# A change to a kernel

A Trainium2 kernel in raw Bass. Each change is traced through the code before it is run; then its result is given, and at the end why.

## The inputs

From the reference program:

~~~python
D_MODEL = 1024
BATCH = 1
SEQ = 256
DEPTH = 1
DEC_BATCH = 1
DEC_SEQ = 1024
PAST_LEN = 256
GRID_W = 64
EPS = 1e-6
D_FOURIER = 256
N_FOURIER_GROUPS = 4
D_FOURIER_GROUP = D_FOURIER // N_FOURIER_GROUPS
D_CONV = 256
CONV_WIDTH = 31
D_MLSTM = 512
N_HEADS_M = 4
HEAD_DIM_M = D_MLSTM // N_HEADS_M
N_DIRS = 2
CHUNK = 128
N_GATES = 2 * N_DIRS * N_HEADS_M
D_MIX = D_FOURIER + D_CONV + D_MLSTM
D_IN_PROJ = D_FOURIER + 2 * D_CONV + 4 * D_MLSTM + N_GATES
N_EXPERTS = 16
N_EXPERT_GROUPS = 4
EXPERTS_PER_GROUP = N_EXPERTS // N_EXPERT_GROUPS
TOP_K = 2
D_EXPERT = 256
N_MOD = 6
kernel_name = 'hybrid_fnet_conformer_mlstm_moe_diffusion_step'
~~~

The reference program's inputs, by name, type and shape:

~~~text
x_prompt: float32 [1, 256, 1024]
x_sample: float32 [1, 1024, 1024]
state_C: float32 [1, 1, 2, 4, 128, 128]
state_n: float32 [1, 1, 2, 4, 128]
state_m: float32 [1, 1, 2, 4]
c: float32 [1, 1024]
c_ctx: float32 [1024]
w_ada: float32 [1, 1024, 6144]
b_ada: float32 [1, 6144]
norm1_g: float32 [1, 1024]
norm2_g: float32 [1, 1024]
w_in: float32 [1, 1024, 2832]
w_fnet: float32 [1, 256, 256]
w_dw: float32 [1, 31, 256]
b_dw: float32 [1, 256]
conv_ln_g: float32 [1, 256]
conv_ln_b: float32 [1, 256]
w_pw: float32 [1, 256, 256]
b_gate: float32 [1, 16]
g_mh: float32 [1, 512]
w_out: float32 [1, 1024, 1024]
w_router: float32 [1024, 16]
b_router: float32 [16]
w_exp_gate: float32 [1, 16, 1024, 256]
w_exp_up: float32 [1, 16, 1024, 256]
w_exp_down: float32 [1, 16, 256, 1024]
final_g: float32 [1024]
~~~

## The kernel

This version passes the check below. Parts that the changes do not touch are left out, as marked.

~~~python
import numpy as np
import concourse.bass as bass
from concourse import mybir
from contextlib import ExitStack
F32 = mybir.dt.float32
F32R = mybir.dt.float32r
I32 = mybir.dt.int32
BF16 = mybir.dt.bfloat16
U32 = mybir.dt.uint32
ALU = mybir.AluOpType
ACT = mybir.ActivationFunctionType
AX = mybir.AxisListType
P = 128
D = 1024
KD = D // P
TP, TS = 256, 1024
T = TP + TS
NT = T // P
PT_TILES = TP // P
HT = T // 2
HTILES = NT // 2
GW = HT // 2
NH, HD = 4, 128
NE, NGRP, EPG = 16, 4, 4
FE = 256
TAPS, PAD = 31, 15
EPS = 1e-6
GRID_W = 64
NCH = 23
XA, CA, GT, QQ, KK, OO = 0, 2, 4, 6, 10, 14
NSLOT = 18
NADA = 48
ADA_FIRST = 16
ROWG = 36
# ... lines 35 to 40 left out
def program(nc, a, o):
# ... lines 42 to 53 left out
    RA = sbuf("RA", [P, 8 * T])
    RS = sbuf("RS", [P, 4 * D])
    RB = sbuf("RB", [P, NSLOT * T])
    RC = sbuf("RC", [P, NT * NH * (HD + 1)])
    RW = sbuf("RW", [P, 4 * D])
    RE = sbuf("RE", [P, 3 * T])
# ... lines 60 to 70 left out
    gvec = sbuf("gvec", [ROWG, 3])
# ... lines 72 to 77 left out
    dec = sbuf("dec", [P, 2, NH, NT])
    small = sbuf("small", [ROWG, 4, NT])
# ... lines 80 to 82 left out
    PT = RB[:, :].rearrange("p (h s t) -> p h s t", h=2, s=NSLOT)
    vaug = RC[:, :].rearrange("p (t h e) -> p t h e", t=NT, h=NH)
    raw = RW[:, :].rearrange("p (r k n) -> p r k n", r=4, k=KD)
    LI = RE[0:ROWG, 0:T]
    LF = RE[0:ROWG, T:2 * T]
    fbuf = RE[:, 2 * T:3 * T].rearrange("p (b t) -> p b t", b=2)
    def xtile(t):
        h, i = divmod(t, HTILES)
        base = (h * NSLOT + (10 if h == 0 else 0)) * HT + i * D
        return RB[:, base:base + D]
    def xntile(t):
        h, i = divmod(t, HTILES)
        base = (h * NSLOT + (0 if h == 0 else 8)) * HT + i * D
        return RB[:, base:base + D]
    ADA_ORDER = (0, 1, 2, 3, 8, 9, 10, 11, 4, 5, 6, 7, 12, 13, 14, 15)
    ADA_HOME = ((RW, 2), (RW, 3), (RA, 0), (RA, 1), (RA, 2), (RA, 5), (RA, 6), (RA, 7),
                (RA, 3), (RA, 4), (RA, 8), (RA, 9), (RC, 0), (RC, 1), (RC, 2), (RC, 3))
# ... lines 100 to 103 left out
    possel = RB[0:16, 8 * HT:8 * HT + D].rearrange("r (i p) -> r i p", p=P)
    posb = (NSLOT + 16) * HT
    postab = RB[0:16, posb:posb + 512]
    poscol = RB[:, posb + 512:posb + 1024]
    SPAN0 = HT - TP
    HEAD = SPAN0 - PAD
    va = HTILES * NH * (HD + 1)
    uhead = RC[:, va:va + 2 * (PAD + SPAN0)].rearrange("p (j t) -> p j t", j=2)
    ub = (NSLOT + OO) * HT
    urest = RB[:, ub:ub + 2 * (3 * PAD + HT)].rearrange("p (j t) -> p j t", j=2)
    psum = ctx.enter_context(nc.psum_tensor("psum", [P, 8, 512], F32))
    row1 = RE[:, 0:ADA_FIRST * P]
    MROWS = [(64, 0, 0, 14), (96, 0, 14, 28), (64, 14, 28, 32)]
    ROWS64, ROWS96 = 18 * P, 14 * P
    def modrow(b):
# ... lines 119 to 131 stand in the diff
    ctp = RS[:, 1792:2816].rearrange("p (t v k) -> p t v k", t=2, v=2)
    sq = RS[:, 2816:2816 + 2 * HT].rearrange("p (j t) -> p j t", j=2)
    cts = RW[:, :].rearrange("p (r v k) -> p r v k", r=4, v=2)
    alt = sbuf("alt", [P, 1])
    ones1 = sbuf("ones1", [P, 1])
    Hd = RA[:, :].rearrange("p (d t e) -> p d t e", d=2, t=NT)
# ... lines 138 to 147 left out
    def wout(k):
        reg = RS if k < 4 else RC
        return reg[:, (k % 4) * D:(k % 4 + 1) * D]
    g2row = RC[:, 4 * D:5 * D]
    A2 = RW[:, 0:2 * D].rearrange("p (s c) -> p s c", s=2)
    B2 = RW[:, 2 * D:4 * D].rearrange("p (s c) -> p s c", s=2)
    rb = (NSLOT + 10) * HT
    ga1 = RB[:, rb:rb + 2 * D].rearrange("p (s c) -> p s c", s=2)
    ga2 = RB[:, rb + 2 * D:rb + 4 * D].rearrange("p (s c) -> p s c", s=2)
    fg = RB[:, rb + 4 * D:rb + 5 * D]
    NX = 2
    xr = RB[:, 10 * HT:10 * HT + NX * D].rearrange("p (b c) -> p b c", b=NX)
    x1 = RA[:, :].rearrange("p (t c) -> p t c", t=NT)
    h2 = RE[:, 0:2 * D].rearrange("p (b c) -> p b c", b=2)
    h2T = [RB[:, GT * HT:GT * HT + D].rearrange("p (k t) -> p k t", k=KD),
           RB[:, (NSLOT + GT) * HT:(NSLOT + GT) * HT + D].rearrange("p (k t) -> p k t", k=KD)]
# ... lines 164 to 208 left out
    mrow_out = sem("mrow_out")
# ... lines 210 to 248 left out
    zero_out = sem("zero_out")
# ... lines 250 to 272 left out
    cm_ps = sem("cm_ps")
    cm_ev = sem("cm_ev")
    vtr_ps = sem("vtr_ps")
    v_ok = sem("v_ok")
    gates_ev = sem("gates_ev")
# ... lines 278 to 280 left out
    u_ok = sem("u_ok")
    conv = sem("conv")
# ... lines 283 to 291 left out
    cen_ok = sem("cen_ok")
# ... lines 293 to 300 left out
    gstep = sem("gstep")
    gact = sem("gact")
    gout = sem("gout")
    gm_out = sem("gm_out")
    gtr_ps = sem("gtr_ps")
    gcol_ok = sem("gcol_ok")
    wcol_ok = sem("wcol_ok")
    dec_in = sem("dec_in")
    dec_ok = sem("dec_ok")
    st_in = sem("st_in")
# ... lines 311 to 333 left out
    out_done = sem("out_done")
    gm_dram = nc.dram_tensor("gm_scratch", (2, NH, T), F32, kind="Internal").ap()
    dec_dram = nc.dram_tensor("dec_scratch", (2, NH, NT), F32, kind="Internal").ap()
    UNITS = []
    for i in range(TS // P):
        UNITS += [(2, 0, PT_TILES + i), (3, 1, NT - 1 - i)]
        if i < PT_TILES:
            UNITS += [(0, 0, i), (1, 1, PT_TILES - 1 - i)]
# ... lines 342 to 345 left out
    TILE_Q = {t: q for q, (_, t) in enumerate(DONE)}
    def due(n, lag):
        last = n == NU - 1
        return [q for q, (m, _) in enumerate(DONE) if m + lag == n or (last and m + lag > n)]
    def tile_cols(t):
        h, i = divmod(t, HTILES)
        return h, slice(i * P, (i + 1) * P)
# ... lines 353 to 355 left out
    CONV_ALL = 2 * TAPS + 2 * TAPS + 4 * TAPS
    FN = []
    for q, (n, dst) in enumerate((
            (TP, [(0, TP, 0, 0)]),
            (512, [(0, SPAN0, 0, TP), (SPAN0, 512, 1, 0)]),
            (1, [(0, 1, 1, 512 - SPAN0)]),
            (511, [(0, 511, 1, 513 - SPAN0)]))):
        for j in range(2):
            FN.append(((2 * q + j) % 4, n, dst))
    GBANK = (0, 1, 4, 5)
# ... lines 366 to 371 stand in the diff
        place[r] += n
        return reg[:, place[r] - n:place[r]]
    NTE = NT * NE
# ... lines 375 to 380 left out
    free0 = 10 * HT + NX * D
    pairs_a = [RB[:, free0 + i * 4 * NE * BATCH:free0 + (i + 1) * 4 * NE * BATCH] for i in range(2)]
# ... lines 383 to 390 left out
    assert place[0] <= 3 * T and place[1] <= 4 * D and place[2] <= 4 * D
    block = ctx.enter_context(nc.Block())
    @block.sync
    def _(sp):
# ... lines 395 to 398 left out
        for h in range(2):
            n0 = h * NCH
# ... lines 401 to 416 left out
            if h == 0:
                for t in range(HTILES, NT):
                    sp.dma_start(xtile(t), a["x_sample"][(t - PT_TILES) * P:(t - PT_TILES + 1) * P, :]).then_inc(x_in[t], 16)
# ... lines 420 to 422 left out
            else:
                start = 0
            with sp.Fori(start, 7) as i:
# ... lines 426 to 433 stand in the diff
                    if h == 1:
                        load_ada(i * 2 + (ADA_FIRST + 28 + j), 2 + j, i * 2 + (ADA_FIRST + 28 + j - 1))
        sp.wait_ge(cm_ps, 2 * NCH)
# ... lines 437 to 441 left out
        for q in range(2):
            for n, p0 in ((ROWS64, 64), (ROWS96, 96)):
                src = a["b_ada64"] if p0 == 64 else a["b_ada96"]
                sp.dma_start(RA[p0 + q:p0 + q + 1, 4 * T:4 * T + n], src.rearrange("(a n) -> a n", a=1)).then_inc(pos_in, 16)
        sp.wait_ge(wlo_ok, 2 * NCH)
# ... lines 447 to 452 left out
        for b in range(3):
            sp.dma_start(modrow_dram[:, MROWS[b][2] * P:MROWS[b][3] * P], modrow(b)).then_inc(mrow_out, 16)
        sp.wait_ge(conv, 2 * TAPS)
# ... lines 456 to 470 stand in the diff
            sp.dma_start(Cst[:, 2 + d, :, HD:E1], a["state_n"][d].rearrange("h (d a) -> d h a", a=1),
                         allow_slow_non_contiguous=True).then_inc(st_in, 16)
        sp.wait_ge(ct_used, TS // P)
        for n, (c, d, t) in enumerate(UNITS):
            if n >= 2:
                sp.wait_ge(e_ok, NH * (n - 1))
            sp.dma_start(nmb[:, n % 2], gm_dram[d][:, t * P:(t + 1) * P].partition_broadcast(P)).then_inc(nmb_in[n % 2], 16)
# ... lines 478 to 482 left out
        for c in range(2):
            last = max(n for n in range(NU) if UNITS[n][0] == c)
            sp.wait_ge(c_ok, NH * (last + 1))
            sp.dma_start(o[2][0, 0, c].rearrange("h d e -> d h e"), Cst[:, c, :, 0:HD]).then_inc(out_done, 16)
            sp.dma_start(o[3][0, 0, c].rearrange("h (d a) -> d h a", a=1), Cst[:, c, :, HD:E1],
                         allow_slow_non_contiguous=True).then_inc(out_done, 16)
# ... lines 489 to 491 left out
        sp.dma_start(g2row, a["norm2_g"].partition_broadcast(P)).then_inc(rows_b, 16)
        sp.wait_ge(mrow_out, 48)
        for q in range(2):
            sp.dma_start(A2[:, q], modrow_dram[q, 2 * D:3 * D].partition_broadcast(P)).then_inc(rows_b, 16)
            sp.dma_start(B2[:, q], modrow_dram[q, D:2 * D].partition_broadcast(P)).then_inc(rows_b, 16)
        for q in range(2):
            sp.dma_start(ga1[:, q], modrow_dram[q, 0:D].partition_broadcast(P)).then_inc(rows_b, 16)
        def load_x(t):
            src = a["x_prompt"][t * P:(t + 1) * P] if t < PT_TILES else xs_dram[(t - PT_TILES) * P:(t - PT_TILES + 1) * P]
# ... lines 501 to 513 left out
        for q in range(2):
            sp.dma_start(ga2[:, q], modrow_dram[q, 3 * D:4 * D].partition_broadcast(P)).then_inc(rows_b, 16)
        sp.dma_start(fg, a["final_g"].partition_broadcast(P)).then_inc(rows_b, 16)
# ... lines 517 to 543 left out
        sp.wait_ge(out_done, 16 * 6)
# ... lines 545 to 551 left out
    def _(gp):
        nc.gpsimd.memset(ident[:, :], 0.0).then_inc(ident_ok, 1)
        gp.wait_ge(ident_ok, 1)
        gp.affine_select(out=ident[:, :], in_=ident[:, :], compare_op=ALU.not_equal, fill=1.0, base=0,
# ... lines 556 to 558 left out
        nc.gpsimd.memset(RC[:, 4 * D:5 * D], 0.0).then_inc(ident_ok, 1)
# ... lines 560 to 563 left out
        gp.wait_ge(const_ok, 3)
        gp.affine_select(out=maskf[:, :], in_=maskf[:, :], compare_op=ALU.is_ge, fill=NEG, base=0,
                         pattern=[[1, P]], channel_multiplier=-1).then_inc(const_ok, 1)
        gp.affine_select(out=maskb[:, :], in_=maskb[:, :], compare_op=ALU.is_ge, fill=NEG, base=0,
                         pattern=[[-1, P]], channel_multiplier=1).then_inc(const_ok, 1)
        gp.wait_ge(ident_ok, 4)
        for t in range(NT):
            gp.wait_ge(ss_ok, t + 1)
            nc.gpsimd.tensor_scalar(ss[:, 1, t:t + 1], ss[:, 0, t:t + 1], 1.0 / D, EPS, ALU.mult, ALU.add)\
                .then_inc(rstd_ok, 1)
            gp.wait_ge(rstd_ok, 2 * t + 1)
# ... lines 575 to 579 left out
        def head_rms(q):
            t = DONE[q][1]
            gp.wait_ge(hsq_ok, NH * (q + 1))
            nc.gpsimd.tensor_scalar(hss[:, 1, t], hss[:, 0, t], 1.0 / HD, EPS, ALU.mult, ALU.add).then_inc(hrs_ok, 1)
            gp.wait_ge(hrs_ok, 2 * q + 1)
# ... lines 585 to 590 stand in the diff
        gp.wait_ge(mrow_ok, 2)
        gp.wait_ge(zero_out, 16)
        nc.gpsimd.memset(vaug[:, :, :, HD], 1.0).then_inc(ones_ok, 1)
        gp.wait_ge(gtr_ps, 4)
        gp.wait_ge(mrow_out, 48)
        nc.gpsimd.memset(Cst[:, 0:2], 0.0).then_inc(ones_ok, 1)
        for n, (c, d, t) in enumerate(UNITS):
            gp.wait_ge(den_ok, 3 * (n + 1))
            if n == 0:
                gp.wait_ge(fn_ps, FN_ALL)
            nc.gpsimd.tensor_tensor(Hd[:, d, t].rearrange("p (h e) -> p h e", h=NH), numb[:, :, 0:HD],
                                    dens[:, 2, :].unsqueeze(2).broadcast_to([P, NH, HD]), ALU.mult).then_inc(h_ok, 1)
            for q in due(n, 0):
                gp.wait_ge(h_ok, n + 1)
# ... lines 605 to 607 left out
        gp.wait_ge(var_ps, 2)
        nc.gpsimd.memset(onesd[:, :], 1.0).then_inc(const_ok, 1)
        gp.wait_ge(conv, 2 * TAPS)
        nc.gpsimd.memset(upper, 1.0).then_inc(tab_ok, 1)
        gp.wait_ge(tab_ok, 1)
        gp.affine_select(out=upper, in_=upper, compare_op=ALU.is_ge, fill=0.0, base=-1,
                         pattern=[[1, P]], channel_multiplier=-1).then_inc(tab_ok, 1)
        def root(n, col):
            gp.wait_ge(ss_ok, n)
            nc.gpsimd.tensor_scalar(ss[:, 1, col:col + 1], ss[:, 0, col:col + 1], 1.0 / D, EPS, ALU.mult, ALU.add).then_inc(rstd_ok, 1)
            gp.wait_ge(rstd_ok, 2 * n - 1)
# ... lines 619 to 624 left out
        gp.wait_ge(route_ok, 2)
        for b in range(2):
            gp.wait_ge(h2_out[b], 16 * (NT // 2))
        for r in range(2):
            nc.gpsimd.tensor_copy(idxc[:, r], idxU[:, r:r + 1]).then_inc(idx_ok, 1)
        for r in range(2):
            gp.wait_ge(idx_ok, r + 1)
            fetch(r)
        gp.wait_ge(xg_full[0], 16)
        nc.gpsimd.tensor_copy(idxc[:, 0], idxU[:, 2:3]).then_inc(idx_ok, 1)
        def add_rows(r, n, following):
            gp.wait_ge(yb_ok, n + 2)
            if not isinstance(n, int) or n > 0:
                gp.wait_ge(added, n * 16)
            gp.wait_ge(idxs_ok, n + 1)
# ... lines 640 to 642 left out
        gp.wait_ge(route_ok, 4)
        gp.wait_ge(x1_out, 16 * NT)
        nc.gpsimd.tensor_copy(idxsc[:, 0], idxS[:, 0:1]).then_inc(idxs_ok, 1)
        pairs = gp.value_load(tripm[0:1, 1:2], min_val=1, max_val=NBLK // 2 - 3)
        def refill(i, j):
            gp.wait_ge(xt_ps, i * 2 + (j + 1))
            gp.wait_ge(idx_ok, i * 2 + (3 + j))
            gp.wait_ge(xg_full[1 - j], i * 16 + 16 * (j + 1))
# ... lines 651 to 668 left out
    def _(act):
# ... lines 670 to 683 left out
        act.dma_start(gvec[:, :], a["gvec"]).then_inc(pos_in, 16)
# ... lines 685 to 693 left out
        def squares_of_input(t):
            if t < PT_TILES:
                act.wait_ge(x_in[t], 16)
            else:
                act.wait_ge(x_pos, 2 * (t - PT_TILES + 1))
# ... lines 699 to 703 left out
        def position_rows(s):
            act.wait_ge(posr_ps, s + 1)
            nc.scalar.activation(xntile(s + PT_TILES)[:, 0:512], psum[:, 4 + s % 4, :], ACT.Copy).then_inc(pos_ev, 1)
# ... lines 707 to 721 left out
        def evac_half(h):
            for k in range(KD):
# ... lines 724 to 733 left out
                for b, (c0, c1) in enumerate(((0, TP), (TP, HT))):
                    s = 0 if (h == 0 and b == 0) else 1
                    nc.scalar.activation(fbuf[:, k % 2, c0:c1], psum[:, 4 + 2 * (k % 2) + b, 0:c1 - c0], ACT.Identity,
                                         scale=sc1[:, s, k:k + 1], bias=mod[:, s, k:k + 1]).then_inc(f_ok, 1)
        def evac_chunk(n1, bank, dst):
            act.wait_ge(cm_ps, n1)
            nc.scalar.activation(dst, psum[:, bank:bank + 2, 0:GW], ACT.Copy).then_inc(cm_ev, 1)
# ... lines 741 to 744 left out
        def high(r, full, free):
            act.wait_ge(raw_full[r], full)
            if free is not None:
                act.wait_ge(cm_ps, free)
# ... lines 749 to 753 left out
        for h in range(2):
            n0 = h * NCH
            evac_half(h)
            if h == 0:
                high(1, 16, None)
                for t in range(PT_TILES, HTILES):
                    store_sample(t)
                act.wait_ge(ident_ok, 5)
                act.dma_start(acc_dram[T:T + P], RC[:, 4 * D:5 * D]).then_inc(zero_out, 16)
            else:
                act.wait_ge(xs_out, 16 * (NT - PT_TILES))
            act.wait_ge(cm_ps, n0 + 1)
# ... lines 766 to 768 left out
            cols = slice(h * HT, (h + 1) * HT)
            nc.scalar.activation(LI[:, cols].rearrange("p (g t) -> p g t", g=2), psum[0:ROWG, bank:bank + 2, 0:GW],
                                 ACT.Identity, bias=gvec[:, 0:1]).then_inc(gates_ev, 1)
            nc.scalar.activation(LF[:, cols].rearrange("p (g t) -> p g t", g=2),
                                 psum[64:64 + ROWG, bank:bank + 2, 0:GW], ACT.Copy).then_inc(cm_ev, 1)
            high_after(n0)
            def slot(i, j):
                high_after(n0 + 1 + j, i)
                evac_chunk(i * 2 + (n0 + 2 + j), 2 * ((n0 + 1 + j) % 2), slot_ap(h, i * 2 + j))
                ada_part(j, i * 2 + (ADA_FIRST + 14 * h + j + 1))
                if isinstance(i, int) and i == 0 and j == 0:
                    if h == 1:
                        ada_row(modrow(0)[:, 13 * P:14 * P], 1, 14)
                else:
                    col = i * (2 * P) + (j - 1) * P
                    ada_row(modrow(h)[:, col:col + P] if isinstance(col, int) else modrow(h)[:, bass.ds(col, P)], 1 - j,
                            i * 2 + (14 * h + j))
            for j in range(2):
                if h == 0:
# ... lines 788 to 793 stand in the diff
            act.wait_ge(cm_ev, n0 + 7)
# ... lines 795 to 807 stand in the diff
                                     psum[:, 5, 0:3 * P].rearrange("p (t e) -> p t e", e=HD), ACT.Copy).then_inc(v_ok, 1)
            for j in range(NH):
                n = n0 + V0 + j
                if h == 0:
                    store_sample(HTILES + j)
                high_after(n)
                if j == 0:
# ... lines 815 to 820 stand in the diff
                                     psum[:, 2 * (n % 2):2 * (n % 2) + 2, 0:GW], ACT.Copy).then_inc(cm_ev, 1)
                if j >= 1:
                    v_tokens(j - 1)
# ... lines 824 to 826 left out
            for c in range(4):
                n = n0 + O0 + c
                if n + 2 < 2 * NCH:
                    high_after(n)
                if h == 1 and c == 0:
                    act.wait_ge(conv, CONV_ALL)
# ... lines 833 to 837 left out
        act.wait_ge(cm_ev, 2 * NCH)
# ... lines 839 to 844 left out
        def squares(h):
            act.wait_ge(cen_ok, 2 * (h + 1))
# ... lines 847 to 850 left out
        def conv_silu(h):
            act.wait_ge(var_ok, h + 1)
            nc.scalar.activation(sq[:, 0], sq[:, 0], ACT.Ln).then_inc(rst_ok, 1)
            act.wait_ge(rst_ok, 2 * h + 1)
            nc.scalar.activation(sq[:, 1], sq[:, 0], ACT.Exp, scale=-0.5).then_inc(rst_ok, 1)
            act.wait_ge(scl_ok, h + 1)
            for j in range(2):
# ... lines 858 to 867 stand in the diff
        squares(1)
        for q in range(4):
            act.wait_ge(gtr_ps, q + 1)
            src = psum[:, GBANK[q], 0:NT * ROWG].rearrange("p (t r) -> p t r", r=ROWG)
            for d in range(2):
                nc.scalar.activation(gcol[:, q, :, d, :], src[:, :, 32 * d:32 * d + NH], ACT.Copy if q == 0 else ACT.Exp)\
                    .then_inc(gcol_ok, 1)
        act.wait_ge(dec_in, 16)
        nc.scalar.activation(dec[:, :, :, :], dec[:, :, :, :], ACT.Exp).then_inc(dec_ok, 1)
        conv_silu(1)
        act.wait_ge(ct_used, TS // P)
        nc.scalar.activation(YT[:, :, TP:TP + 512], psum[:, 6:8, :], ACT.Copy).then_inc(yt_ok, 1)
        act.wait_ge(yt_ps, 2)
        nc.scalar.activation(YT[:, :, TP + 512:NK], psum[:, 4, 0:2].unsqueeze(2), ACT.Copy).then_inc(yt_ok, 1)
# ... lines 882 to 886 left out
        for q, (bank, n, dst) in enumerate(FN):
            act.wait_ge(fn_ps, q + 1)
            for (c0, c1, h, col) in dst:
                nc.scalar.activation(PT[:, h, XA + q % 2, col:col + c1 - c0], psum[:, bank, c0:c1], ACT.Copy).then_inc(fn_ok, 1)
        act.wait_ge(wcol_ok, 3)
        def decays(n):
            act.wait_ge(e_ok, NH * (n + 1))
            nc.scalar.activation(Dm[:, n % 2], Dm[:, n % 2], ACT.Exp).then_inc(exp_ok, 1)
        decays(0)
        decays(1)
        for n, (c, d, t) in enumerate(UNITS):
# ... lines 898 to 900 left out
            for hd in range(NH):
                nc.scalar.activation(kw[:, n % 2, hd], psum[:, 1, hd * P:(hd + 1) * P], ACT.Copy,
                                     scale=gcol[:, 2, t, d, hd:hd + 1]).then_inc(kw_ok, 1)
# ... lines 904 to 906 left out
            for hd in range(NH):
                nc.scalar.activation(t1b[:, n % 2, hd], psum[:, 4 + hd // 2, (hd % 2) * E1:(hd % 2 + 1) * E1], ACT.Copy,
                                     scale=gcol[:, 1, t, d, hd:hd + 1]).then_inc(t1_ok, 1)
# ... lines 910 to 980 left out
    def _(pe):
# ... lines 982 to 1024 left out
        for h in range(2):
# ... lines 1026 to 1042 left out
            def chunk(r, split, ev, first=False):
                pe.wait_ge(wlo_ok, split)
                if ev is not None:
                    pe.wait_ge(cm_ev, ev)
# ... lines 1047 to 1062 left out
                last.then_inc(cm_ps, 1)
# ... lines 1064 to 1073 left out
            def slot(i, j):
                n = n0 + 1 + j
                chunk(n % 2, i * 2 + (n + 1), i * 2 + (n - 1) if n > 1 else i * 2)
                first = h == 0 and j == 0 and isinstance(i, int)
                ada_slot(j, i * 16 + 16 * (7 * h + 1), None if first else i * 2 + (14 * h + j), i * 2 + (14 * h + j + 3))
# ... lines 1079 to 1083 left out
            def v_transposes(j):
                pe.wait_ge(cm_ev, n0 + V0 + j + 1)
# ... lines 1086 to 1092 left out
                last.then_inc(vtr_ps, 1)
# ... lines 1094 to 1099 left out
            with pe.Fori(0, 2) as i:
# ... lines 1101 to 1118 left out
        pe.wait_ge(cm_ev, 2 * NCH)
# ... lines 1120 to 1130 left out
                for j in range(2):
                    last = mm(psum[:, 2 * h + g, 0:GW], onesd[:, :], sq[:, j, g * GW:(g + 1) * GW], j == 0, j == 1)
            last.then_inc(var_ps, 1)
        def gate_columns():
# ... lines 1135 to 1141 stand in the diff
                last.then_inc(gtr_ps, 1)
        variance(0)
        pe.wait_ge(cen_ok, 4)
        for j in range(2):
            for t in range(PT_TILES):
                for v in range(2):
# ... lines 1148 to 1155 stand in the diff
                for v in range(2):
                    last = mm(psum[:, 6 + j, :], AB[:, PT_TILES + i, v, j * P:(j + 1) * P], cts[:, i % 4, v, :],
                              i + v == 0, i + v == TS // P)
            last.then_inc(ct_used, 1)
        pe.wait_ge(gcol_ok, 8)
        for j in range(2):
            for i in range(TS // P):
                last = mm(psum[:, 4, j:j + 1], AB[:, PT_TILES + i, 0, j * P:(j + 1) * P], alt[:, :], i == 0, i == TS // P - 1)
# ... lines 1164 to 1179 left out
        for q, (bank, n, dst) in enumerate(FN):
# ... lines 1181 to 1184 left out
            for j in range(2):
                rhs = (YT[:, j, 0:TP], YT[:, j, TP:TP + 512], YT[:, j, TP + 512:NK], YT[:, j, TP + 1:TP + 512][:, ::-1])[kind]
# ... lines 1187 to 1347 left out
    def _(dve):
# ... lines 1349 to 1374 left out
        def modulation(i):
            dve.wait_ge(cols_ps, 2 * i + 3)
            k = slice(4 * i, 4 * i + 4)
            kc = slice(KD + 4 * i, KD + 4 * i + 4)
            cols = psum[:, 2 * i, 0:2 * ADA_FIRST].rearrange("p (m s) -> p s m", s=2)
            g1 = colv[:, C_G1 + 4 * i:C_G1 + 4 * i + 4].unsqueeze(1).broadcast_to([P, 2, 4])
            nc.vector.tensor_tensor(mod[:, :, k], cols[:, :, k], bada[:, k].unsqueeze(1).broadcast_to([P, 2, 4]), ALU.add).then_inc(mod_ok, 1)
            nc.vector.tensor_tensor(mod[:, :, kc], cols[:, :, kc], bada[:, kc].unsqueeze(1).broadcast_to([P, 2, 4]), ALU.add).then_inc(mod_ok, 1)
# ... lines 1383 to 1386 left out
        def split_input(h):
            for k in range(KD):
# ... lines 1389 to 1392 left out
                if h == 1 and k == 0:
                    dve.wait_ge(cm_ps, NCH)
                nc.vector.tensor_copy(hT[:, 0, k], fbuf[:, k % 2]).then_inc(hT_ok, 1)
                dve.wait_ge(hT_ok, 2 * g + 1)
                nc.vector.tensor_tensor(hT[:, 1, k], fbuf[:, k % 2], hT[:, 0, k].bitcast(F32), ALU.subtract)\
                    .then_inc(hT_ok, 1)
        def low(n0, n1):
            for n in range(n0, n1):
                r = n % 2
                dve.wait_ge(whi_ok, n + 1)
                nc.vector.tensor_tensor(spl[:, r, 1], raw[:, r], spl[:, r, 0].bitcast(F32), ALU.subtract).then_inc(wlo_ok, 1)
        def first_tap(pieces):
            for j, u, out, n in pieces:
                nc.vector.tensor_scalar(out, u[:, 0:n], colv[:, C_WDW + j:C_WDW + j + 1], colv[:, C_BDW + j:C_BDW + j + 1],
                                        ALU.mult, ALU.add).then_inc(conv, 1)
        def taps(pieces, base, i0, i1):
            m = len(pieces)
            with dve.Fori(i0, i1) as i:
                for q, (j, u, out, n) in enumerate(pieces):
# ... lines 1412 to 1417 stand in the diff
            for hd in range(NH):
                nc.vector.scalar_tensor_tensor(PT[:, h, QQ + hd, cols], psum[:, 7, hd * P:(hd + 1) * P],
                                               colv[:, C_GMH + hd:C_GMH + hd + 1], PT[:, h, OO + hd, cols],
                                               ALU.mult, ALU.mult).then_inc(mix_ok, 1)
        low(0, 1)
        split_input(0)
        low(1, 2)
        add_pos(HTILES)
        add_pos(HTILES + 1)
        low(2, 3)
        for t in range(HTILES + 2, NT):
            add_pos(t)
        low(3, 4)
        norm(HTILES)
        norm(HTILES + 1)
        low(4, 5)
        for t in range(HTILES + 2, NT):
            norm(t)
        low(5, 9)
        dve.wait_ge(gt_sig, 1)
        dve.wait_ge(ident_ok, 6)
        nc.vector.tensor_tensor(uprompt[:, :, PAD:PAD + TP], PT[:, 0, CA:CA + 2, 0:TP], PT[:, 0, GT:GT + 2, 0:TP],
                                ALU.mult).then_inc(u_ok, 1)
        nc.vector.memset(uhead[:, :, 0:PAD], 0.0).then_inc(u_ok, 1)
        nc.vector.tensor_tensor(uhead[:, :, PAD:], PT[:, 0, CA:CA + 2, TP:HT], PT[:, 0, GT:GT + 2, TP:HT],
                                ALU.mult).then_inc(u_ok, 1)
        dve.wait_ge(u_ok, 3)
        prompt = [(j, uprompt[:, j], PT[:, 0, CA + j, 0:TP], TP) for j in range(2)]
        head = [(j, uhead[:, j], PT[:, 0, CA + j, TP:TP + HEAD], HEAD) for j in range(2)]
        rest = [p for j in range(2) for p in ((j, urest[:, j], PT[:, 0, CA + j, TP + HEAD:HT], PAD),
                                              (j, urest[:, j, PAD:], PT[:, 1, CA + j], HT))]
        first_tap(prompt)
        for k in range(5):
            taps(prompt, 0, 1 + 6 * k, 7 + 6 * k)
            low(9 + k, 10 + k)
        first_tap(head)
        for k in range(6):
            taps(head, 2 * TAPS, 1 + 5 * k, 6 + 5 * k)
            low(14 + k, 15 + k)
        low(20, 25)
# ... lines 1458 to 1473 stand in the diff
                dve.wait_ge(conv, CONV_ALL)
# ... lines 1475 to 1539 stand in the diff
                                    ALU.add).then_inc(var_ok, 1)
            dve.wait_ge(rst_ok, 2 * (h + 1))
            x = PT[:, h, CA:CA + 2]
            nc.vector.tensor_tensor(x, x, sq[:, 1].unsqueeze(1).broadcast_to([P, 2, HT]), ALU.mult).then_inc(scl_ok, 1)
# ... lines 1544 to 1566 left out
        for n, (c, d, t) in enumerate(UNITS):
# ... lines 1568 to 1592 left out
            for q in due(n, 3):
                ft = DONE[q][1]
                dve.wait_ge(hrs_ok, 2 * (q + 1))
                nc.vector.tensor_tensor(Hd[:, 1, ft].rearrange("p (h e) -> p h e", h=NH),
                                        Hd[:, 0, ft].rearrange("p (h e) -> p h e", h=NH),
                                        hss[:, 2, ft].unsqueeze(2).broadcast_to([P, NH, HD]), ALU.mult).then_inc(hn_ok, 1)
# ... lines 1599 to 1602 left out
        def then(ins):
            rsteps[0] += 1
            ins.then_inc(rstep, 1)
# ... lines 1606 to 1634 left out
        dve.wait_ge(conv, 2 * TAPS)
# ... lines 1636 to 1775 left out
        def a_low(r, n):
            dve.wait_ge(ah_ok, n)
            nc.vector.tensor_tensor(aTl[:, r].rearrange("p j t -> p (j t)"), psum[:, 6, 0:2 * P],
                                    aTh[:, r].rearrange("p j t -> p (j t)"), ALU.subtract).then_inc(at_ok, 1)
        def x_low(r, n):
            dve.wait_ge(xt_ok, n)
            nc.vector.tensor_tensor(xTl[:, r].rearrange("p k t -> p (k t)"), psum[:, 4, 0:SK * P],
                                    xTh[:, r].rearrange("p k t -> p (k t)"), ALU.subtract).then_inc(xl_ok, 1)
# ... lines 1784 to 1833 left out
def host_arrays(x):
    f = np.float32
    cut = np.ascontiguousarray
# ... lines 1837 to 1872 left out
    ch = angles(64, np.arange(64), np.arange(64))
# ... lines 1874 to 1918 left out
~~~

## The check

Each version is built for the chip and then run in the instruction-level simulator with its race detector on. The run must end, and the outputs must be finite and agree with the reference within bounds. A version can fail by a data race, a semaphore race, a deadlock, NaN or inf, wrong values, a read of memory that it has not written, or a refusal by the build. The simulator fills memory that was never written with NaN and refuses most reads of bytes that still belong to an earlier tile. The race detector takes semaphore waits and drains, with what follows from them, as order. Queue order serves between TensorE's matmuls and transposes, except in the row-tile case below; on another engine it does not order a compute instruction's write after an earlier compute instruction's read, whatever the distance. It also counts as data races, when nothing orders them, two engines on one PSUM bank and 32-partition quadrant, reads included; two matmuls from different row tiles of one tiling mode into one bank and quadrant; and two Pool instructions in which different Q7 cores both read or both write the same 16 partitions, the cores being counted from each operand's start partition. A wait on an engine's compute instruction covers its earlier compute instructions. Most reads of SBUF or PSUM bytes last written under another tensor's name are refused, padding included.

## Change 1, to the kernel above

~~~diff
--- before.py
+++ after.py
@@ -119,13 +119,14 @@
         part, place, c0, c1 = MROWS[b]
         return RE[part:part + 2, place * P:(place + c1 - c0) * P]
     AB = RA[:, 0:4 * T].rearrange("p (t v c) -> p t v c", t=NT, v=2)
-    rowF = RA[0:ROWG, 4 * T:5 * T]
-    rowG = RA[0:ROWG, 5 * T:6 * T]
     NK = TP + TS // 2 + 1
     YT = RA[:, 6 * T:6 * T + 2 * NK].rearrange("p (j k) -> p j k", j=2)
     rowC = RE[0:ROWG, 2 * T:3 * T]
     rowD = RB[0:ROWG, GT * HT:(GT + 2) * HT]
-    rowE = RB[0:ROWG, (NSLOT + GT) * HT:(NSLOT + GT + 2) * HT]
+    rowE = RC[0:ROWG, va:va + T]
+    rowG = RC[0:ROWG, va + T:va + 2 * T]
+    rowF = RB[0:ROWG, (NSLOT + KK + 2) * HT:(NSLOT + KK + 4) * HT]
+    rowW = RB[0:ROWG, (NSLOT + GT) * HT:(NSLOT + GT + 2) * HT]
     wf = RS[:, 0:1024].rearrange("p (v j c) -> p v j c", v=2, j=2)
     wpw = RS[:, 1024:1536].rearrange("p (j c) -> p j c", j=2)
     bdcs = RS[:, 1536:1792]
@@ -366,6 +367,7 @@
     FN_ALL = len(FN)
     FN_DONE = [sum(len(f[2]) for f in FN[:q + 1]) for q in range(FN_ALL)]
     GOUT_ALL = 19
+    GSTEPS = 25
     place = [2 * D, 0, 0]
     def scratch(n, r=0):
         reg = (RE, RS, RC)[r]
@@ -426,8 +428,19 @@
                 for j in range(2):
                     load_proj(None, (n0 + 1 + j) % 2, i * 2 + (1 + j), i * 2 + (n0 + j))
                     load_ada(i * 2 + (ADA_FIRST + 14 * h + j), 2 + j, i * 2 + (ADA_FIRST + 14 * h + j - 1))
+            if h == 1:
+                sp.wait_ge(gout, GOUT_ALL)
+                for d in range(2):
+                    sp.dma_start(gm_dram[d], rowG[32 * d:32 * d + NH, :]).then_inc(gm_out, 16)
+                    sp.dma_start(dec_dram[d], small[32 * d:32 * d + NH, 3, :]).then_inc(gm_out, 16)
+                    sp.dma_start(o[4][0, 0, d:d + 1, :].rearrange("a h -> h a"), small[32 * d:32 * d + NH, 2, 0:1],
+                                 allow_slow_non_contiguous=True).then_inc(out_done, 16)
             for c in range(V0, O0):
                 load_proj(None, (n0 + c) % 2, c, n0 + c - 1)
+            if h == 1:
+                sp.wait_ge(gm_out, 64)
+                sp.dma_start(dec[:, :, :, :].rearrange("p d h t -> p (d h t)"),
+                             dec_dram.rearrange("d h t -> (d h t)").partition_broadcast(P)).then_inc(dec_in, 16)
             with sp.Fori(0, 2) as i:
                 for j in range(2):
                     load_proj(None, (n0 + O0 + j) % 2, i * 2 + (O0 + j), i * 2 + (n0 + O0 + j - 1))
@@ -456,15 +469,6 @@
         sp.dma_start(CONSTB, a["tables"].partition_broadcast(P)).then_inc(tab_in, 16)
         sp.dma_start(tokid, a["tokid"]).then_inc(tab_in, 16)
         sp.dma_start(wr[:, :, :], a["w_router"]).then_inc(tab_in, 16)
-        sp.wait_ge(gout, GOUT_ALL)
-        for d in range(2):
-            sp.dma_start(gm_dram[d], rowG[32 * d:32 * d + NH, :]).then_inc(gm_out, 16)
-            sp.dma_start(dec_dram[d], small[32 * d:32 * d + NH, 3, :]).then_inc(gm_out, 16)
-            sp.dma_start(o[4][0, 0, d:d + 1, :].rearrange("a h -> h a"), small[32 * d:32 * d + NH, 2, 0:1],
-                         allow_slow_non_contiguous=True).then_inc(out_done, 16)
-        sp.wait_ge(gm_out, 64)
-        sp.dma_start(dec[:, :, :, :].rearrange("p d h t -> p (d h t)"),
-                     dec_dram.rearrange("d h t -> (d h t)").partition_broadcast(P)).then_inc(dec_in, 16)
         sp.wait_ge(gtr_ps, 4)
         for d in range(2):
             sp.dma_start(Cst[:, 2 + d, :, 0:HD], a["state_C"][d].rearrange("h d e -> d h e")).then_inc(st_in, 16)
@@ -585,6 +589,7 @@
             nc.gpsimd.tensor_tensor(hss[:, 2, t], hss[:, 1, t], mhalf[:, 0:NH], ALU.pow).then_inc(hrs_ok, 1)
         gp.wait_ge(ada_ev, 4 + NADA - ADA_FIRST)
         gp.wait_ge(pos_in, 64 + 64)
+        gp.wait_ge(cen_ok, 4)
         for p0, n in ((64, ROWS64), (96, ROWS96)):
             rows = RE[p0:p0 + 2, 0:n]
             nc.gpsimd.tensor_tensor(rows, rows, RA[p0:p0 + 2, 4 * T:4 * T + n], ALU.add).then_inc(mrow_ok, 1)
@@ -788,6 +793,11 @@
                     for t in ((HTILES, HTILES + 1), (HTILES + 2, HTILES + 3, HTILES + 4))[j]:
                         squares_of_input(t)
                 slot(0, j)
+            if h == 1:
+                act.wait_ge(gstep, 10)
+                nc.scalar.activation(rowC, rowC, ACT.Exp, scale=-1.0).then_inc(gact, 1)
+                act.wait_ge(gact, 1)
+                nc.scalar.activation(rowC, rowC, ACT.Ln, bias=1.0).then_inc(gact, 1)
             with act.Fori(1, 3) as i:
                 for j in range(2):
                     slot(i, j)
@@ -795,13 +805,19 @@
             nc.scalar.activation(PT[:, h, GT:GT + 2], PT[:, h, GT:GT + 2], ACT.Sigmoid).then_inc(gt_sig, 1)
             if h == 0:
                 act.wait_ge(xs_out, 16 * (HTILES - PT_TILES))
-            with act.Fori(3, 7) as i:
+            with act.Fori(3, 6) as i:
                 for j in range(2):
                     slot(i, j)
+            if h == 1:
+                act.wait_ge(gout, GOUT_ALL)
+            for j in range(2):
+                slot(6, j)
             def v_tokens(j):
                 act.wait_ge(vtr_ps, h * NH + j + 1)
                 if h == 0 and j == 0:
                     act.wait_ge(zero_out, 16)
+                if h == 1 and j == 0:
+                    act.wait_ge(gm_out, 64)
                 nc.scalar.activation(vaug[:, 5 * h:5 * h + 2, j, 0:HD],
                                      psum[:, 4, 0:2 * P].rearrange("p (t e) -> p t e", e=HD), ACT.Copy).then_inc(v_ok, 1)
                 nc.scalar.activation(vaug[:, 5 * h + 2:5 * h + 5, j, 0:HD],
@@ -815,6 +831,7 @@
                     act.wait_ge(hT_ok, 2 * KD * (h + 1))
                     if h == 1:
                         act.wait_ge(u_ok, 4)
+                        act.wait_ge(gstep, GSTEPS)
                 if j >= 2:
                     act.wait_ge(vtr_ps, h * NH + j - 1)
                 nc.scalar.activation(fbuf[:, j % 2].rearrange("p (g t) -> p g t", g=2),
@@ -858,10 +875,6 @@
                 nc.scalar.activation(PT[:, h, CA + j], PT[:, h, CA + j], ACT.Silu, scale=colv[:, C_LNG + j:C_LNG + j + 1],
                                      bias=colv[:, C_LNB + j:C_LNB + j + 1]).then_inc(z_ok, 1)
         squares(0)
-        act.wait_ge(gstep, 10)
-        nc.scalar.activation(rowC, rowC, ACT.Exp, scale=-1.0).then_inc(gact, 1)
-        act.wait_ge(gact, 1)
-        nc.scalar.activation(rowC, rowC, ACT.Ln, bias=1.0).then_inc(gact, 1)
         act.wait_ge(yt_ps, 1)
         nc.scalar.activation(YT[:, :, 0:TP], psum[:, 4:6, 0:TP], ACT.Copy).then_inc(yt_ok, 1)
         conv_silu(0)
@@ -1135,7 +1148,7 @@
             pe.wait_ge(gout, GOUT_ALL)
             pe.wait_ge(yt_ok, 1)
             pe.wait_ge(var_ok, 1)
-            for q, row in enumerate((LF, rowC, rowD, LI)):
+            for q, row in enumerate((LF, rowW, rowD, LI)):
                 for t in range(NT):
                     last = nc.tensor.transpose(psum[:, GBANK[q], t * ROWG:(t + 1) * ROWG], row[:, t * P:(t + 1) * P],
                                                ident[0:ROWG, 0:ROWG])
@@ -1148,8 +1161,9 @@
                     last = mm(psum[:, 4 + j, 0:TP], AB[:, t, v, j * P:(j + 1) * P], ctp[:, t, v, :], t + v == 0, t + v == 2)
         last.then_inc(yt_ps, 1)
         for i in range(TS // P):
-            if i == 6:
+            if i == 2:
                 gate_columns()
+            if i == 4:
                 variance(1)
             pe.wait_ge(raw_full[i % 4], 16 * ((NCH if i % 4 < 2 else (NADA - ADA_FIRST) // 2) + i // 4 + 1))
             for j in range(2):
@@ -1412,6 +1426,73 @@
                     dve.wait_ge(conv, i * m + (base + q + 1 - m))
                     nc.vector.scalar_tensor_tensor(out, u[:, bass.ds(i, n)], colv[:, bass.ds(i * 2 + (C_WDW + j), 1)], out,
                                                    ALU.mult, ALU.add).then_inc(conv, 1)
+        steps = [0]
+        def link(ins):
+            steps[0] += 1
+            ins.then_inc(gstep, 1)
+            dve.wait_ge(gstep, steps[0])
+        SEQ = ((0, TP), (TP, T))
+        fw, bk = slice(0, NH), slice(32, 32 + NH)
+        mprev, mlast, decs, deco = (small[:, i, :] for i in range(4))
+        ch = lambda ap: ap.rearrange("p (c t) -> p c t", t=P)
+        per = lambda ap, r, c0, c1: ap[r, c0 // P:c1 // P].unsqueeze(2).broadcast_to([NH, (c1 - c0) // P, P])
+        def gate_logs():
+            dve.wait_ge(cm_ev, NCH + 1)
+            dve.wait_ge(gates_ev, 2)
+            dve.wait_ge(u_ok, 4)
+            link(nc.vector.memset(rowD, 0.0))
+            link(nc.vector.memset(rowE, 0.0))
+            link(nc.vector.tensor_copy(rowE[fw, :], LI[fw, :]))
+            link(nc.vector.tensor_scalar(rowD[fw, :], LF[fw, :], gvec[fw, 1:2], None, ALU.add))
+        def gate_reversed():
+            for c0, c1 in SEQ:
+                link(nc.vector.tensor_copy(rowE[bk, c0:c1][:, ::-1], LI[bk, c0:c1]))
+                link(nc.vector.tensor_scalar(rowD[bk, c0:c1][:, ::-1], LF[bk, c0:c1], gvec[bk, 1:2], None, ALU.add))
+            link(nc.vector.memset(rowC, 0.0))
+            link(nc.vector.scalar_tensor_tensor(rowC, rowD, -1.0, rowD, ALU.mult, ALU.max))
+        def gate_sums():
+            link(nc.vector.memset(rowF, 1.0))
+            link(nc.vector.memset(rowF[:, 0:T:P], 0.0))
+            dve.wait_ge(gact, 2)
+            link(nc.vector.scalar_tensor_tensor(rowD, rowD, 0.0, rowC, ALU.min, ALU.subtract))
+            link(nc.vector.tensor_tensor_scan(rowC, rowF, rowD, 0.0, ALU.mult, ALU.add))
+        def gate_maxima():
+            dve.wait_ge(zero_out, 16)
+            link(nc.vector.tensor_tensor_scan(rowG[:, 0:TP], rowD[:, 0:TP], rowE[:, 0:TP], 0.0, ALU.add, ALU.max))
+            link(nc.vector.tensor_tensor_scan(rowG[:, TP:T], rowD[:, TP:T], rowE[:, TP:T], gvec[:, 2:3], ALU.add, ALU.max))
+            link(nc.vector.tensor_tensor(rowF, rowG, rowC, ALU.subtract))
+            link(nc.vector.tensor_tensor(rowE, rowE, rowC, ALU.subtract))
+        def gate_forward():
+            link(nc.vector.memset(mprev[:, 0:1], 0.0))
+            link(nc.vector.tensor_copy(mprev[:, 1:2], rowG[:, P - 1:P]))
+            link(nc.vector.tensor_copy(mprev[:, PT_TILES:PT_TILES + 1], gvec[:, 2:3]))
+            link(nc.vector.tensor_copy(mprev[:, PT_TILES + 1:NT], rowG[:, TP + P - 1:T - 1:P]))
+            link(nc.vector.tensor_copy(mlast, rowF[:, P - 1:T:P]))
+            link(nc.vector.tensor_tensor(decs, mprev, mlast, ALU.subtract))
+            nc.vector.tensor_scalar(LI[fw, :], rowG[fw, :], -1.0, None, ALU.mult).then_inc(gout, 1)
+            nc.vector.tensor_copy(LF[fw, :], rowE[fw, :]).then_inc(gout, 1)
+            nc.vector.tensor_tensor(ch(rowD[fw, :]), ch(rowE[fw, :]), per(mlast, fw, 0, T), ALU.subtract).then_inc(gout, 1)
+        def gate_backward(c0, c1):
+            rev = lambda ap: ap[bk, c0:c1][:, ::-1]
+            nc.vector.tensor_scalar(rev(LI), rowG[bk, c0:c1], -1.0, None, ALU.mult).then_inc(gout, 1)
+            nc.vector.tensor_copy(rev(LF), rowE[bk, c0:c1]).then_inc(gout, 1)
+            nc.vector.tensor_tensor(ch(rev(rowW)), per(mprev, bk, c0, c1), ch(rowF[bk, c0:c1]), ALU.subtract).then_inc(gout, 1)
+            nc.vector.tensor_tensor(ch(rev(rowD)), ch(rowE[bk, c0:c1]), per(mlast, bk, c0, c1), ALU.subtract).then_inc(gout, 1)
+        def gate_first():
+            link(nc.vector.memset(rowW, 0.0))
+            nc.vector.tensor_tensor(ch(rowW[fw, :]), per(mprev, fw, 0, T), ch(rowF[fw, :]), ALU.subtract).then_inc(gout, 1)
+            gate_backward(*SEQ[0])
+        def gate_rest():
+            gate_backward(*SEQ[1])
+            nc.vector.tensor_copy(deco[fw, :], decs[fw, :]).then_inc(gout, 1)
+            nc.vector.tensor_copy(deco[bk, 0:PT_TILES][:, ::-1], decs[bk, 0:PT_TILES]).then_inc(gout, 1)
+            nc.vector.tensor_copy(deco[bk, PT_TILES:][:, ::-1], decs[bk, PT_TILES:]).then_inc(gout, 1)
+            dve.wait_ge(gout, 15)
+            nc.vector.tensor_copy(decs[:, 0:1], rowG[:, TP - 1:TP]).then_inc(gout, 1)
+            dve.wait_ge(gout, 16)
+            nc.vector.tensor_scalar(rowG[fw, :], rowF[fw, :], -1.0, None, ALU.mult).then_inc(gout, 1)
+            for c0, c1 in SEQ:
+                nc.vector.tensor_scalar(rowG[bk, c0:c1][:, ::-1], rowF[bk, c0:c1], -1.0, None, ALU.mult).then_inc(gout, 1)
         def mix_tile(t):
             h, cols = tile_cols(t)
             dve.wait_ge(htr_ps, t + 1)
@@ -1458,16 +1539,30 @@
         split_input(1)
         nc.vector.tensor_copy(urest[:, :, 0:2 * PAD], uhead[:, :, HEAD:]).then_inc(u_ok, 1)
         nc.vector.memset(urest[:, :, 2 * PAD + HT:], 0.0).then_inc(u_ok, 1)
-        low(25, 32)
+        low(25, 26)
+        gate_logs()
+        low(26, 27)
+        gate_reversed()
+        low(27, 28)
+        gate_sums()
+        low(28, 29)
+        gate_maxima()
+        low(29, 30)
+        gate_forward()
+        low(30, 32)
         dve.wait_ge(gt_sig, 2)
         nc.vector.tensor_tensor(urest[:, :, 2 * PAD:2 * PAD + HT], PT[:, 1, CA:CA + 2], PT[:, 1, GT:GT + 2],
                                 ALU.mult).then_inc(u_ok, 1)
         dve.wait_ge(u_ok, 6)
+        gate_first()
+        low(32, 33)
+        gate_rest()
+        low(33, 34)
         first_tap(rest)
         for k in range(10):
             taps(rest, 4 * TAPS, 1 + 3 * k, 4 + 3 * k)
-            low(32 + k, 33 + k)
-        low(42, 2 * NCH)
+            low(34 + k, 35 + k)
+        low(44, 2 * NCH)
         for h in range(2):
             dve.wait_ge(mean_ps, h + 1)
             if h == 0:
@@ -1475,65 +1570,6 @@
             for j in range(2):
                 x = PT[:, h, CA + j].rearrange("p (g t) -> p g t", g=2)
                 nc.vector.tensor_tensor(x, x, psum[:, 4 + 2 * h:6 + 2 * h, 0:GW], ALU.subtract).then_inc(cen_ok, 1)
-        steps = [0]
-        def link(ins):
-            steps[0] += 1
-            ins.then_inc(gstep, 1)
-            dve.wait_ge(gstep, steps[0])
-        SEQ = ((0, TP), (TP, T))
-        dve.wait_ge(cm_ev, NCH + 1)
-        dve.wait_ge(gates_ev, 2)
-        dve.wait_ge(conv, CONV_ALL)
-        link(nc.vector.memset(rowD, 0.0))
-        link(nc.vector.memset(rowE, 0.0))
-        link(nc.vector.tensor_copy(rowE[0:NH, :], LI[0:NH, :]))
-        link(nc.vector.tensor_scalar(rowD[0:NH, :], LF[0:NH, :], gvec[0:NH, 1:2], None, ALU.add))
-        bk = slice(32, 32 + NH)
-        for c0, c1 in SEQ:
-            link(nc.vector.tensor_copy(rowE[bk, c0:c1][:, ::-1], LI[bk, c0:c1]))
-            link(nc.vector.tensor_scalar(rowD[bk, c0:c1][:, ::-1], LF[bk, c0:c1], gvec[bk, 1:2], None, ALU.add))
-        dve.wait_ge(vtr_ps, 2 * NH)
-        link(nc.vector.memset(rowC, 0.0))
-        link(nc.vector.scalar_tensor_tensor(rowC, rowD, -1.0, rowD, ALU.mult, ALU.max))
-        dve.wait_ge(cm_ps, 2 * NCH)
-        link(nc.vector.memset(rowF, 1.0))
-        link(nc.vector.memset(rowF[:, 0:T:P], 0.0))
-        dve.wait_ge(gact, 2)
-        link(nc.vector.scalar_tensor_tensor(rowD, rowD, 0.0, rowC, ALU.min, ALU.subtract))
-        link(nc.vector.tensor_tensor_scan(rowC, rowF, rowD, 0.0, ALU.mult, ALU.add))
-        link(nc.vector.tensor_tensor_scan(rowG[:, 0:TP], rowD[:, 0:TP], rowE[:, 0:TP], 0.0, ALU.add, ALU.max))
-        link(nc.vector.tensor_tensor_scan(rowG[:, TP:T], rowD[:, TP:T], rowE[:, TP:T], gvec[:, 2:3], ALU.add, ALU.max))
-        link(nc.vector.tensor_tensor(rowF, rowG, rowC, ALU.subtract))
-        link(nc.vector.tensor_tensor(rowE, rowE, rowC, ALU.subtract))
-        mprev, mlast, decs, deco = (small[:, i, :] for i in range(4))
-        link(nc.vector.memset(mprev[:, 0:1], 0.0))
-        link(nc.vector.tensor_copy(mprev[:, 1:2], rowG[:, P - 1:P]))
-        link(nc.vector.tensor_copy(mprev[:, PT_TILES:PT_TILES + 1], gvec[:, 2:3]))
-        link(nc.vector.tensor_copy(mprev[:, PT_TILES + 1:NT], rowG[:, TP + P - 1:T - 1:P]))
-        link(nc.vector.tensor_copy(mlast, rowF[:, P - 1:T:P]))
-        link(nc.vector.tensor_tensor(decs, mprev, mlast, ALU.subtract))
-        fw = slice(0, NH)
-        nc.vector.tensor_scalar(LI[fw, :], rowG[fw, :], -1.0, None, ALU.mult).then_inc(gout, 1)
-        nc.vector.tensor_copy(LF[fw, :], rowE[fw, :]).then_inc(gout, 1)
-        ch = lambda ap: ap.rearrange("p (c t) -> p c t", t=P)
-        per = lambda ap, r, c0, c1: ap[r, c0 // P:c1 // P].unsqueeze(2).broadcast_to([NH, (c1 - c0) // P, P])
-        nc.vector.tensor_tensor(ch(rowC[fw, :]), per(mprev, fw, 0, T), ch(rowF[fw, :]), ALU.subtract).then_inc(gout, 1)
-        nc.vector.tensor_tensor(ch(rowD[fw, :]), ch(rowE[fw, :]), per(mlast, fw, 0, T), ALU.subtract).then_inc(gout, 1)
-        for c0, c1 in SEQ:
-            rev = lambda ap: ap[bk, c0:c1][:, ::-1]
-            nc.vector.tensor_scalar(rev(LI), rowG[bk, c0:c1], -1.0, None, ALU.mult).then_inc(gout, 1)
-            nc.vector.tensor_copy(rev(LF), rowE[bk, c0:c1]).then_inc(gout, 1)
-            nc.vector.tensor_tensor(ch(rev(rowC)), per(mprev, bk, c0, c1), ch(rowF[bk, c0:c1]), ALU.subtract).then_inc(gout, 1)
-            nc.vector.tensor_tensor(ch(rev(rowD)), ch(rowE[bk, c0:c1]), per(mlast, bk, c0, c1), ALU.subtract).then_inc(gout, 1)
-        nc.vector.tensor_copy(deco[fw, :], decs[fw, :]).then_inc(gout, 1)
-        nc.vector.tensor_copy(deco[bk, 0:PT_TILES][:, ::-1], decs[bk, 0:PT_TILES]).then_inc(gout, 1)
-        nc.vector.tensor_copy(deco[bk, PT_TILES:][:, ::-1], decs[bk, PT_TILES:]).then_inc(gout, 1)
-        dve.wait_ge(gout, 15)
-        nc.vector.tensor_copy(decs[:, 0:1], rowG[:, TP - 1:TP]).then_inc(gout, 1)
-        dve.wait_ge(gout, 16)
-        nc.vector.tensor_scalar(rowG[fw, :], rowF[fw, :], -1.0, None, ALU.mult).then_inc(gout, 1)
-        for c0, c1 in SEQ:
-            nc.vector.tensor_scalar(rowG[bk, c0:c1][:, ::-1], rowF[bk, c0:c1], -1.0, None, ALU.mult).then_inc(gout, 1)
         for h in range(2):
             dve.wait_ge(var_ps, h + 1)
             nc.vector.tensor_scalar(sq[:, 0].rearrange("p (g t) -> p g t", g=2), psum[:, 2 * h:2 * h + 2, 0:GW], EPS, None,
~~~

### Trace

1. Inventory, in diff order.
- Views: rowE and rowG move to RC[va..], rowF to RB half 1 slots 12-13. rowW is new in RB half 1 slots 4-5. rowC and rowD stay. GSTEPS = 25.
- SP: the gm/dec/o[4] stores move before the V loads of h=1, the dec load after them.
- Pool: gains `wait_ge(cen_ok, 4)`.
- ACT: Exp/Ln of rowC move after slot(0,·) of h=1. Slot 6 is peeled from the loop behind gout 19. v_tokens waits gm_out 64, and the V evacuation waits gstep 25.
- PE: transposes rowW instead of rowC, with gate_columns at i==2 and variance(1) at i==4.
- DVE: the gate block is cut into functions between low() calls. Its waits on vtr_ps, cm_ps and CONV_ALL go.

2. Bounds. va = 5·4·129 = 2580. rowE is RC 2580..3860 and rowG is 3860..5140, while RC has 5160 columns. rowF is RB (18+12)·640, 1280 wide, exactly slots 12 and 13. rowW is slots 4 and 5. All fit, and no allocation grows.

3. Who holds RC 2580..3378 when rowE is cleared? uhead does. Its last read is the urest copy, u_ok 4. gate_logs has `dve.wait_ge(u_ok, 4)`, which covers that copy and the earlier head taps on the same engine. In the check queue order on VectorE does not order this write after that read, so a wait or an explicit drain is needed, and this wait is present.

4. rowG crosses RC 4096..5120, the zero block that ACT's DMA sends to acc_dram. gate_maxima begins with `dve.wait_ge(zero_out, 16)`, the full count. ACT issued that DMA in h=0. Pool's memset of the block comes before it through ident_ok 5. Ordered.

5. rowD is half 0 slots 4-5. Its readers there are the uprompt and uhead multiplies, u_ok 1 and 3, both covered by u_ok 4. LI and LF need the h=1 gate chunk: gates_ev 2 and cm_ev 24 = NCH+1, which is the LF evacuation. Both are waited.

6. rowC is the first 36 partitions of fbuf. split_input(1) reads fbuf before, on DVE, and the gstep links before `memset(rowC, 0.0)` cover those reads. The next foreign writer is ACT's V evacuation into fbuf, behind gstep 25. The count: logs 4, reversed 4+2 gives 10, sums 4 gives 14, maxima 4 gives 18, forward 6 gives 24, first 1 gives 25. The last rowC read is step 18, `tensor_tensor(rowE, rowE, rowC`. ACT's wait at gstep 10 meets exactly the |x| step, and gact 2 holds DVE until Ln is done.

7. rowF: half 1 slots 12-13 earlier held xntile for h=1 (slots 8..15). Those were transposed before fbuf was filled, and split_input(1) consumed that. The next writer is evacuation of slot index 12 and 13, i.e. slot(6,0) and slot(6,1). Loop trips 3, 4, 5 write indices 6..11 only. The peeled slots sit after `act.wait_ge(gout, GOUT_ALL)`. urest starts at slot 14 and runs 1370 columns upward, so it does not touch rowF.

8. rowW: slots 4-5 of half 1 hold the sigmoid gate. The urest multiply reads them and increments u_ok to 6. `dve.wait_ge(u_ok, 6)` stands before gate_first, whose first act is the memset. All 36 rows are initialised, then fw and both bk ranges are written. Is every transposed row value right? fw is mprev minus rowF and bk is the reversed form, as rowC had. mprev is not altered in between.

9. gout count: forward 3, first 1+4 gives 8, rest 4 gives 12, deco 3 gives 15, decs 16, rowG 17, then 18 and 19. The inner waits at 15 and 16 land on deco's last copy and the decs write. decs[:,0:1] is overwritten only after deco read it, and rowG is overwritten only after decs read it. rev(LI) and rev(LF) write bytes read in linked steps long before. Each pair of SBUF inputs starts at partition 0 or at 32 together, so the cross-quadrant condition in the Trainium skill's Vector page does not arise.

10. Deadlock between ACT and DVE? high_after(n) appears to prepare chunk n+2, by the `n + 2 < 2 * NCH` guard; its body is left out. Before the gstep 10 wait, slots (0,0) and (0,1) give whi_ok 27 and 28. DVE needs 27 for low(26,27), then produces step 10. ACT continues with i=1 (29, 30) and i=2 (31, 32). low(30,32) needs 32. The sigmoid needs cm_ev 30, the evacuation in slot(2,1), so gt_sig 2 arrives. low(32,33) needs 33 from slot(3,0), then gate_rest finishes gout.
ACT's slot(5,1) needs chunk 35, so low(35,36), which follows gate_rest on DVE. So gout 19 is issued before ACT even arrives at its wait. No cycle.

11. SP: the Fori ends by loading chunk 37 behind wlo_ok 36, the low of chunk 35, whose high is made in slot(4,1). It then waits gout 19. Chunk 38's load comes after that, and its high is made in slot(6,0), itself behind gout. DVE's gate_rest needs nothing past chunk 32. gm_out 4·16 = 64 precedes the dec load and serves ACT's v_tokens(0). out_done still totals six DMAs.

12. vaug tiles 5..9 overwrite rowE and rowG. ACT writes them after gout 19 and gm_out 64, so both DVE and the DMA reads are done. Pool's `memset(vaug[:, :, :, HD], 1.0)` also strides through rowG. It waits cen_ok 4, which follows mean_ps, hence PE's v_ok 4·NH, hence ACT's V evacuations issued after its gm_out wait. That orders the DMA read too. Could cen_ok 4 starve? Means need conv and the evacuations, none of which the printed lines tie to mrow_ok.

13. PSUM at i==2: gate_columns writes banks 0, 1, 4, 5. Banks 0-1 held variance(0), with var_ok 1 waited. Banks 4-5 held YT's first part, with yt_ok 1 waited. The open accumulation is in banks 6-7, so `first_mm` clearing elsewhere does not hit it. variance(1) uses banks 2-3. ACT performs squares(1) before its gtr_ps waits, so variance(1) at i==4 can be met. The single columns in bank 4 wait gcol_ok 8.

14. The peeled slot(6, j) passes Python integers: col = 1536 + (j−1)·128 gives 1408 and 1536, ending at 1664 of 1792. It is not the i==0 case. high_after and slot_ap bodies are left out. They already accept the integer 0; whether either treats any integer as first is not visible.

15. Removed waits: cm_ps 2·NCH guarded rowF/rowG in RA, which they have left. vtr_ps 8 guarded fbuf, now replaced by the reverse order in step 6. CONV_ALL remains ahead of centring.

16. Weighing: no fault follows from the printed lines. The riskiest new access is rowG under the zero block and vaug, closed by `dve.wait_ge(zero_out, 16)`, `act.wait_ge(gm_out, 64)` and `gp.wait_ge(cen_ok, 4)`. The remaining doubt is the unseen helpers and other users of RB/RC. The forecast is a pass.

Verdict before the run: it passes the check (chance of passing: 82 in 100).

### Result

The version failed with a data race.

~~~text
RaceCondition: Single-core race (core 0)
WRITE(RE) without proper synchronization with prior op READ(RE) that updates mrow_out to 32, but this WRITE only waited on mrow_out >= 0. Both are SDMA packets (numbered per (queue, engine) ring, over the whole run, in the order their producers registered them): prior is packets on HWDGE queue of SP (qSPDynamicHW) engines 0,1 (#124 on engine 0); current is packets on HWDGE queue of SP (qSPDynamicHW) engines 0,1,2,3,4,5,6,7,8,9,10,11,12,13,14,15 (#129 on engine 0): the two DMAs spray these bytes over their engines differently (or the simulator does not know which engine moves which byte of one  [cut]
Prior Instruction I-297 :  SP DMACopy out=[dt.float32@modrow_scratch_set+1792:[[4096, 2], [1, 1792]]] in=[dt.float32@RE_set+368640:[[3840, 2], [1, 1792]]] queue=qSPDynamicHW mode=Copy oob_is_err=True cce_op=AluOpType.bypass single_packet=False ant_dge_precooked=True  update:S[mrow_out]+=16
Current Instruction I-304 :  SP DMACopy wait:S[gtr_ps]>=4 out=[dt.float32@RE_set+1032:[[3840, 128], [129, 4], [1, 128]]] in=[dt.float32@in_state_C_set:[[128, 128], [16384, 4], [1, 128]]] queue=qSPDynamicHW mode=Copy oob_is_err=True cce_op=AluOpType.bypass single_packet=False ant_dge_precooked=True  update:S[st_in]+=16
~~~

## Trying a fix

The prior access is `modrow(1)`'s store: partition 368640 / 3840 = 96, 1792 columns, `mrow_out` to 32, engines 0 and 1, #124. The current one is the `state_C` load into `Cst` over 16 engines, #129; from RE column 1032 it overwrites those rows. It waits only `gtr_ps`, which says nothing of `mrow_out`. The message's end is cut.

Formerly the four-row `gm_dram` stores followed the modrow stores on the same queue, using engines 0 to 3. `sp.wait_ge(gm_out, 64)` then implied that the earlier reads on engines 0 and 1 were over. The change moved stores and wait ahead, losing this order. SP must wait for all three stores, 48, before the first `Cst` load; that also covers `state_n` and later SP loads.

~~~diff
--- before.py
+++ after.py
@@ -470,4 +470,5 @@
         sp.dma_start(tokid, a["tokid"]).then_inc(tab_in, 16)
         sp.dma_start(wr[:, :, :], a["w_router"]).then_inc(tab_in, 16)
+        sp.wait_ge(mrow_out, 48)
         sp.wait_ge(gtr_ps, 4)
         for d in range(2):
~~~

The three stores each add 16, so 48 means that every read of the modrow rows has ended before `Cst` is loaded. SP has already issued all three, so the wait closes no cycle, and it needs no space. Pool's memset of `Cst[:, 0:2]` has the same wait. The remaining risk is another order once supplied by the late `gm_out` or `dec_in`, in a left-out line. A pass is likely. Chance of passing: 80 in 100.

The patched version passed the check.

The run confirms that the wait removes the reported race and that no other failure remains in the check; the patched version was not run on a chip. This is a cure: the state loads now start only after the modrow reads have ended. It ends only the overlap of these loads with the modrow stores, which was the fault, and takes back nothing of the change. The later `sp.wait_ge(mrow_out, 48)` before the `A2` loads is now redundant but harmless.

## Why change 1 failed

The rule, from the Trainium skill's DMA page: nothing orders DMAs across engines, so a dependent DMA waits for the earlier one's full completion count. Before the change, SP's wait for later packets on the stores' own engines supplied that order instead: within one ring, a later packet's write comes after an earlier packet's read. A chip is exposed too: by the page's swizzle, engine 8 would write partitions 96-97, and nothing makes it wait until engines 0 and 1 have read them. Whether timing ever allows it is not run.

The trace in hindsight. Step 11 followed the moved stores' `gm_out` only to the dec load and to ACT's own wait in `v_tokens`. It never asked what `sp.wait_ge(gm_out, 64)` had ordered at its old place, between `modrow(b)` and the state loads. Step 15 listed removed waits but omitted this one, since it was moved and not deleted. No step visited `sp.dma_start(Cst[:, 2 + d, :, 0:HD]`.

Cst's definition is left out, but Pool's printed `gp.wait_ge(mrow_out, 48)` directly before `nc.gpsimd.memset(Cst[:, 0:2], 0.0)` signals that Cst shares bytes with the modrow rows.

Step 16 ranked rowG's bytes as the riskiest and missed RE. The counts in steps 6 and 9, gstep 25 and gout 19, hold.

To carry over. When a DMA and its completion wait move earlier on a queue, list the DMAs that used to be issued before the moved DMA and check that each later overwrite of their source is still ordered after their reads: by a wait for their own full semaphore count, by a wait for the full count of a later DMA on the same queue whose packets follow theirs on every engine that they use, or, if the overwrite is itself a DMA on their queue, by its moving every shared byte on the same engine as they do.
